# A change to a kernel

A Trainium2 kernel in raw Bass. Each change is traced through the code before it is run; then its result is given, and at the end why.

## The inputs

From the reference program:

~~~python
D_MODEL = 1024
BATCH = 1
SEQ = 256
DEPTH = 1
HEAD_DIM = 64
SWA_Q_HEADS = 8
SWA_KV_HEADS = 2
SWA_GROUP = SWA_Q_HEADS // SWA_KV_HEADS
WINDOW = 128
FOX_HEADS = 4
MLA_HEADS = 4
MLA_Q_RANK = 256
MLA_KV_RANK = 128
MLA_NOPE_DIM = 64
MLA_ROPE_DIM = 32
MLA_V_DIM = 64
ROPE_THETA = 10000.0
REL_BUCKETS = 32
REL_MAX_DIST = 128
D_FF = 2816
CONV_WIDTH = 3
Q_BLOCK = 128
EPS = 1e-6
NEG_INF = -1e30
SWA_WIDTH = SWA_Q_HEADS * HEAD_DIM
FOX_WIDTH = FOX_HEADS * HEAD_DIM
MLA_WIDTH = MLA_HEADS * MLA_V_DIM
MIX_WIDTH = SWA_WIDTH + FOX_WIDTH + MLA_WIDTH
SWA_COLS = (SWA_Q_HEADS + 2 * SWA_KV_HEADS) * HEAD_DIM
FOX_COLS = 3 * FOX_HEADS * HEAD_DIM + FOX_HEADS
MLA_COLS = MLA_Q_RANK + MLA_KV_RANK + MLA_ROPE_DIM
IN_COLS = SWA_COLS + FOX_COLS + MLA_COLS
MLA_QK_DIM = MLA_NOPE_DIM + MLA_ROPE_DIM
GLA_HEADS = 4
GLA_DK = 64
GLA_DV = 128
GLA_KEY_W = GLA_HEADS * GLA_DK
GLA_VAL_W = GLA_HEADS * GLA_DV
GLA_GATE_RANK = 16
GLA_GATE_NORMALIZER = 16.0
GLA_CHUNK = 64
def setup_inputs(seed=0):
    out = dict(first_inputs(seed))
    for name, value in second_inputs(seed + 1).items():
        if name != "x":
            out[name + "_2"] = value
    return out
def setup_inputs(seed=0):
    import zlib
    import numpy as np
    out = dict(_drawn_inputs(seed))
    spreads = {}
    factors = {'swa_sinks': 3.383,
     'b_alpha_2': 4.084,
     'gla_norm_g_2': 3.243,
     'pool_scale_2': 3.422,
     'b_router_group_2': 17.685,
     'b_router_expert_2': 27.131,
     'norm2_g_2': 2.881}
    for name, (base, spread) in spreads.items():
        noise = np.random.default_rng([zlib.crc32(name.encode()), seed]).standard_normal(out[name].shape)
        drawn = base * np.exp(spread * noise) if base else spread * noise
        out[name] = __import__('jax').numpy.asarray(drawn.astype(out[name].dtype))
    for name, factor in factors.items():
        out[name] = (out[name] * factor).astype(out[name].dtype)
    return out
~~~

## The kernel

This version passes the check below. Parts that the changes do not touch are left out, as marked.

~~~python
import math
from contextlib import ExitStack
import numpy as np
import concourse.bass as bass
from concourse import mybir
from concourse.alu_op_type import AluOpType as ALU
P = 128
S = 256
TT = S // P
D = 1024
KD = D // P
HD = 64
SWA_HEADS, SWA_KV, FOX_HEADS, MLA_HEADS = 8, 2, 4, 4
# ... lines 14 to 17 left out
MLA_QK = NOPE + ROPE
# ... lines 19 to 23 left out
FF_TILES = D_FF // P
# ... lines 25 to 34 left out
EXPERTS = GROUPS * PER_GROUP
# ... lines 36 to 38 left out
CH = 32
# ... lines 40 to 43 left out
HALF_K = KD // 2
NORM_PARTS = (2, 4, 2, 2, 2, 2, 2, 2, 2, 8, 2, 1, 1)
WHOLE = (2, 3, 4)
FINAL = 11
# ... lines 48 to 64 left out
LEFT = D // 2
# ... lines 66 to 101 left out
class Chain:
    def __init__(self, engine, sem):
        self.engine, self.sem, self.n, self.extra = engine, sem, 0, 0
    def mark(self, instruction):
        instruction.then_inc(self.sem, 1)
        self.n += 1
    def sync(self):
        self.engine.wait_ge(self.sem, self.n + self.extra)
# ... lines 110 to 112 left out
def build(nc, x_in, units_in, const_in, vec_in, rows_in, small_in, bias_in, out):
# ... lines 114 to 116 left out
    MUL, ADD, SUB, MAX, MIN, EQ, GT = ALU.mult, ALU.add, ALU.subtract, ALU.max, ALU.min, ALU.is_equal, ALU.is_gt
    ds = bass.ds
    mm = nc.tensor.matmul
    ctx = ExitStack()
    with ctx:
        def sb(name, shape, dt=fp32):
            return ctx.enter_context(nc.sbuf_tensor(name, shape, dt))
        def sem(name):
# ... lines 125 to 128 left out
        with nc.sbuf_tensor("rows", [P, RC.size], fp32) as rows:
# ... lines 130 to 134 left out
        X = sb("X", [P, TT, D])
        with nc.sbuf_tensor("HN", [P, TT, D], fp32) as HN:
            pass
        third_high = sb("third_high", [P, UNIT], f32r)
        with nc.sbuf_tensor("HT", [P, KD, S], fp32) as HT:
            pass
        XW = sb("xw", [P, 2, KD, CH])
# ... lines 142 to 145 left out
        rstd = sb("rstd", [P, len(NORM_PARTS), 8])
# ... lines 147 to 153 left out
        psum = ctx.enter_context(nc.psum_tensor("psum", [P, 8, 512], fp32))
        with nc.sbuf_tensor("arena", [P, ARENA], fp32) as arena:
# ... lines 156 to 187 left out
        def r_(name):
            return rows[:, RC[name]]
        def s_(name):
            return small[:, SC[name]]
        ident, ones, tri, stri, btri = c_("ident"), c_("ones"), c_("tri"), c_("stri"), c_("btri")
# ... lines 193 to 267 left out
        with nc.sbuf_tensor("tables_ahead", [P, A.at], fp32):
            with nc.sbuf_tensor("slot_onehot", [P, TT, SLOTS], f32r) as PGR:
# ... lines 270 to 276 left out
        TW = A.tile((MORE + 1) * 2 * EXPERTS)
# ... lines 278 to 280 left out
        x_loaded, const_loaded, vec_loaded, rows_loaded, small_loaded = map(
            sem, ("x_loaded", "const_loaded", "vec_loaded", "rows_loaded", "small_loaded"))
        ident_loaded, second_loaded = sem("ident_loaded"), sem("second_loaded")
        unit_loaded = [sem(f"unit_loaded{i}") for i in range(RING)]
        unit_used = sem("unit_used")
        squares_summed, eps_added, rstd_ready = map(sem, ("squares_summed", "eps_added", "rstd_ready"))
        hn_dve, hn_act, tr_done, ht_dve, ht_act = map(sem, ("hn_dve", "hn_act", "tr_done", "ht_dve", "ht_act"))
        x_ready, y_done, t2_ready = sem("x_ready"), sem("y_done"), sem("t2_ready")
        half_done = sem("half_done")
        bias_loaded = sem("bias_loaded")
        evac_dve, evac_act = sem("evac_dve"), sem("evac_act")
        lat_hn, lat_tr, lat_ct, lat_up, q_split, qk_rot, qk_tr, qmt_sb, kmt_sb = map(
            sem, ("lat_hn", "lat_tr", "lat_ct", "lat_up", "q_split", "qk_rot", "qk_tr", "qmt_sb", "kmt_sb"))
        fz_ready, flog_ready, flf_ready, ft_sb, fq_sb, fk_sb, fox_pads = map(
            sem, ("fz_ready", "flog_ready", "flf_ready", "ft_sb", "fq_sb", "fk_sb", "fox_pads"))
        group_tr, gt_dve, gt_act = map(sem, ("group_tr", "gt_dve", "gt_act"))
        s_done, s_read, mx_ready, exp_done, pt_done, pt_sb, pv_done, o_sb = map(
            sem, ("s_done", "s_read", "mx_ready", "exp_done", "pt_done", "pt_sb", "pv_done", "o_sb"))
        hi_ready, lo_ready, ht_hi, ht_lo, af_parts = map(sem, ("hi_ready", "lo_ready", "ht_hi", "ht_lo", "af_parts"))
        tap_last, gate_conv, gelu_done, act_ready = map(
            sem, ("tap_last", "gate_conv", "gelu_done", "act_ready"))
        al_done, al_sb, z_done, z_abs, z_log, la_ready, bc_done, exps_done = map(
            sem, ("al_done", "al_sb", "z_done", "z_abs", "z_log", "la_ready", "bc_done", "exps_done"))
        rank_hi, rank_lo, ot_hi, ot_lo, yp_hi, yp_lo = map(
            sem, ("rank_hi", "rank_lo", "ot_hi", "ot_lo", "yp_hi", "yp_lo"))
        g_dve, g_act, kend_tr, kend_sb, v_sb, st_done, st_sb, inc_done, states_ready, o_done, ohn_ready = map(
            sem, ("g_dve", "g_act", "kend_tr", "kend_sb", "v_sb", "st_done", "st_sb", "inc_done",
                  "states_ready", "o_done", "ohn_ready"))
        merged_hi, merged_lo = sem("merged_hi"), sem("merged_lo")
        ot_tr, ot_sb, pool_in, pool_sums, pm_ready, pool_done, yp_sb, merged = map(
            sem, ("ot_tr", "ot_sb", "pool_in", "pool_sums", "pm_ready", "pool_done", "yp_sb", "merged"))
        lg_done, top_in, top_exp, m_ready, rank_done, pg_ready = map(
            sem, ("lg_done", "top_in", "top_exp", "m_ready", "rank_done", "pg_ready"))
        last_product = sem("last_product")
        total_ready, tasks_ready = sem("total_ready"), sem("tasks_ready")
        xs_done, xs_dve, xs_act = map(sem, ("xs_done", "xs_dve", "xs_act"))
        hn_hi, hn_lo = sem("hn_hi"), sem("hn_lo")
        table_in, table_done, table_sb = map(sem, ("table_in", "table_done", "table_sb"))
        pad_zero, starts_ready, xw_ready, sums_sb, folded, silu_done, ae_ready = map(
            sem, ("pad_zero", "starts_ready", "xw_ready", "sums_sb", "folded", "silu_done", "ae_ready"))
        y_hi, y_lo, scattered = map(sem, ("y_hi", "y_lo", "scattered"))
# ... lines 322 to 331 stand in the diff
        slots = [ring[:, k, :] for k in range(RING)]
        slot_loaded = list(unit_loaded)
        loaded_ahead = [len(range(k, U_EXP, RING)) for k in range(RING)]
        expert_slots = [(U_EXP + k) % RING for k in range(RING)] + list(range(RING, DEEP))
        slots += [more_units[:, k, :] for k in range(DEEP - RING - 2)] + [hn_space, rows_space]
        slot_loaded += [ident_loaded, vec_loaded, bias_loaded, const_loaded, small_loaded, rows_loaded]
        loaded_ahead += [1] * (DEEP - RING)
        def unit(engine, n, i=0):
            if n < U_EXP:
                engine.wait_ge(unit_loaded[n % RING], 16 * (n // RING + 1) + 16 * i)
                return ring[:, n % RING, :]
            at = expert_slots[(n - U_EXP) % DEEP]
            engine.wait_ge(slot_loaded[at], 16 * (loaded_ahead[at] + (n - U_EXP) // DEEP + 1) + 16 * i)
            return slots[at]
        def splits(n):
            return n - U_FFN + 1
        def gate_of(e):
            return U_EXP if e == 0 else U_EXP - 1 + 3 * e
        def down_of(e):
            return UNITS - 1 if e == EXPERTS - 1 else U_EXP + 4 + 3 * e
# ... lines 352 to 355 left out
        def split_hi(act, n, i=0):
            w = unit(act, n, i)
            if slot_free_at(n) is not None:
                act.wait_ge(unit_used, i * RING + slot_free_at(n))
            nc.scalar.activation(parts_slot(n)[0], w, ACT.Copy).then_inc(hi_ready, 1)
# ... lines 361 to 371 left out
        def _(sp):
            sp.dma_start(X[:, 0, :], x_in[:, 0, :]).then_inc(x_loaded, 16)
            sp.dma_start(X[:, 1, :], x_in[:, 1, :]).then_inc(second_loaded, 16)
            sp.dma_start(vec[:, :], vec_in).then_inc(vec_loaded, 16)
            for n in range(RING):
                sp.dma_start(ring[:, n, :], units_in[n]).then_inc(unit_loaded[n], 16)
                if n == 1:
                    sp.dma_start(rows[:, :], rows_in.to_broadcast([P, RC.size])).then_inc(rows_loaded, 16)
                    sp.dma_start(bias, bias_in).then_inc(bias_loaded, 16)
                if n == 3:
                    sp.dma_start(const[:, P:], const_in[:, P:]).then_inc(const_loaded, 16)
                    sp.dma_start(small[:, :], small_in).then_inc(small_loaded, 16)
            rounds = (U_EXP - RING) // RING
            with sp.Fori(0, rounds) as i:
                for k in range(RING):
                    sp.wait_ge(unit_used, i * RING + (k + 1))
                    sp.dma_start(ring[:, k, :], units_in[ds(i * RING + (RING + k), 1)]
                                 .rearrange("a p n -> p (a n)")).then_inc(unit_loaded[k], 16)
            for n in range(RING + rounds * RING, U_EXP):
                sp.wait_ge(unit_used, n - RING + 1)
                sp.dma_start(ring[:, n % RING, :], units_in[n]).then_inc(unit_loaded[n % RING], 16)
            for k in range(DEEP):
                at = expert_slots[k]
                if k < RING:
                    sp.wait_ge(unit_used, U_EXP + k - RING + 1)
                if k == DEEP - 1:
                    sp.wait_ge(xs_done, 8)
                sp.dma_start(slots[at], units_in[U_EXP + k]).then_inc(slot_loaded[at], 16)
            with sp.Fori(0, (UNITS - U_EXP) // DEEP - 1) as i:
                for k in range(DEEP):
                    at = expert_slots[k]
                    sp.wait_ge(unit_used, i * DEEP + (U_EXP + k + 1))
                    sp.dma_start(slots[at], units_in[ds(i * DEEP + (U_EXP + DEEP + k), 1)]
                                 .rearrange("a p n -> p (a n)")).then_inc(slot_loaded[at], 16)
            sp.wait_ge(total_ready, 1)
            total = sp.value_load(totali[0:1, 0:1], min_val=0, max_val=TASKS)
            with sp.If(total > 0):
                sp.wait_ge(tasks_ready, 1)
                with sp.Fori(0, total) as t:
                    sp.wait_ge(unit_used, t + UNITS)
                    for k in range(3):
                        u = sp.value_load(taski[0:1, ds(t + k * TASKS, 1)], min_val=0, max_val=UNITS - 1)
                        sp.dma_start(ring[:, k, :], units_in[ds(u, 1)]
# ... lines 415 to 423 stand in the diff
        def _(pe):
            busy_with = HT[:, :, :].rearrange("p a b -> p (a b)")
            def stay_busy(count, bank=0, data=busy_with, n=512):
                for _ in range(count):
                    mm(psum[:, bank, 0:n], ident, data[:, 0:n], start=True, stop=True)
            def transposes(stage):
                for tt in range(TT):
# ... lines 431 to 436 left out
                    src = X if stage == 4 else HN
                    for b in range(KD // 2):
                        for k in range(2):
                            at = k * S + tt * P
                            last = nc.tensor.transpose(psum[:, b, at:at + P],
                                                       src[:, tt, (2 * b + k) * P:(2 * b + k + 1) * P], ident)
# ... lines 443 to 447 left out
            def feature_quarter(bank, w, q, first=False):
                half = q // 2
                for k in range(4 * (q % 2), 4 * (q % 2) + 4):
                    if first and half == 0 and k % 2 == 0:
                        ht_ready(0, k)
                    last = mm(psum[:, bank, half * S:half * S + S], w[:, k * FF_CHUNK + half * P:k * FF_CHUNK + half * P + P],
                              HT[:, k, :], start=k == 0, stop=k == KD - 1)
                return last
            def token_quarter(bank, w, q, n=256):
                tt = q // 2
                for k in range(4 * (q % 2), 4 * (q % 2) + 4):
                    last = mm(psum[:, bank, tt * S:tt * S + n], HT[:, k, tt * P:(tt + 1) * P],
                              w[:, k * FF_CHUNK:k * FF_CHUNK + n], start=k == 0, stop=k == KD - 1)
                return last
            def key_value_unit(bank, w):
                for q in range(2):
                    feature_quarter(bank, w, q, first=True)
                for tt in range(TT):
                    for k in range(KD):
                        last = mm(psum[:, bank, S + tt * P:S + (tt + 1) * P], HT[:, k, tt * P:(tt + 1) * P],
                                  w[:, k * FF_CHUNK + P:k * FF_CHUNK + 2 * P], start=k == 0, stop=k == KD - 1)
                return last
            def rows_out(n0, count, lhs, ready=None):
                for j in range(count):
                    if ready is not None:
                        pe.wait_ge(ready, max(j + 1, 2))
                    w = unit(pe, n0 + j)
                    for kk in range(2):
                        for tt in range(TT):
                            for n in range(2):
                                last = mm(psum[:, 4 + 2 * tt + n, :], lhs[:, 2 * j + kk, tt * P:(tt + 1) * P],
# ... lines 479 to 483 left out
            stay_busy(3, 4, X[:, 0, :], 256)
            transposes(0)
            def logits(s):
                if s >= 2:
                    pe.wait_ge(s_read, s - 1)
                for qb in range(TT):
# ... lines 490 to 500 left out
                    last = mm(o, l, r, start=True, stop=True)
# ... lines 502 to 510 left out
            def values(s):
# ... lines 512 to 524 left out
                mm(o[:, HD:P], PT[:, s % 2, 2, :], v[1], start=False, stop=True).then_inc(pv_done, 1)
# ... lines 526 to 537 left out
            key_value_unit(4, unit(pe, U_PROJ)).then_inc(unit_used, 1)
# ... lines 539 to 599 left out
            mm(psum[:, 7, :], CKT[:, 0:P], s_("ukv"), start=True, stop=True).then_inc(lat_up, 1)
# ... lines 601 to 608 left out
            mm(psum[:, 4, :], CKT[:, P:S], s_("ukv"), start=True, stop=True).then_inc(lat_up, 1)
# ... lines 610 to 877 left out
            for tt in range(TT):
                for k in range(KD):
                    if tt == 0 and k % 2 == 0:
                        ht_ready(4, k)
                    last = mm(psum[:, 4, tt * NR:(tt + 1) * NR], HT[:, k, tt * P:(tt + 1) * P], wr[:, k, :],
# ... lines 883 to 887 left out
            mm(psum[:, 5, 2 * EXPERTS:4 * EXPERTS], ones, both, start=True, stop=True)
            mm(psum[:, 5, 0:2 * EXPERTS], stri, both, start=True, stop=True).then_inc(rank_done, 1)
# ... lines 890 to 892 left out
            for g in range(8):
# ... lines 894 to 897 left out
                for bank, m, slots in gathered(g):
                    for tt in range(TT):
                        for part in (HNH, HNL):
                            last = mm(bank, part[:, tt, m * P:(m + 1) * P], PGR[:, tt, slots],
                                      start=tt == 0 and part is HNH, stop=tt == TT - 1 and part is HNL)
                last.then_inc(xs_done, 1)
            def expert_up(x, w, ks):
                for k in ks:
                    a, r = k % HALF_K * 2 * D_EXP, CH * (k % QUADS)
                    last = mm(psum[r:r + CH, 0, :], x[:, k, :], w[:, a:a + 2 * D_EXP], start=k < QUADS,
                              stop=k >= KD - QUADS)
                return last
            def expert_fold():
                for b in range(4):
                    last = mm(psum[:, 1, b * CH:(b + 1) * CH], TS[:, b * P:(b + 1) * P], c_("fold"), start=True,
                              stop=True)
                return last
            def expert_down(w, banks=(2, 2), at=0, size=512):
                for n in range(2):
                    for f in range(2):
                        a, r = f * D + n * 512 + at, (2 * n + f) * CH
                        last = mm(psum[r:r + CH, banks[n], 0:size], AE[:, f, :], w[:, a:a + size], start=True, stop=True)
                return last
            def scatter(par, tt, bank, first=False, final=False, columns=slice(0, 512)):
                for part in range(2):
                    for n in range(2):
                        rows_of = slice(n * HD, (n + 1) * HD)
                        last = mm(psum[:, bank + n, columns], W[rows_of, par, tt * P:(tt + 1) * P],
                                  YH[rows_of, par, part * 512 + columns.start:part * 512 + columns.stop],
                                  start=first and part == 0, stop=final and part == 1)
                return last
            def table(bank, at):
                for tt in range(TT):
                    for a in range(TOP_K):
                        last = mm(psum[:, bank, at:at + 2 * EXPERTS], RH[:, tt, a, :], RW[:, tt, a, :],
                                  start=tt == 0 and a == 0, stop=tt == TT - 1 and a == TOP_K - 1)
                return last
            def experts(e, i=0):
                x = XW[:, (e + 1) % 2]
                pe.wait_ge(xw_ready, i * TURN + (e + 2))
                pe.wait_ge(sums_sb, i * TURN + (e + 1))
                for g in range(2):
                    expert_up(x, unit(pe, gate_of(e + 1) + g, i), range(g * HALF_K, (g + 1) * HALF_K)
                              ).then_inc(unit_used, 1)
                if e == 0:
                    pe.wait_ge(table_sb, 1)
                w = unit(pe, down_of(e), i)
                pe.wait_ge(ae_ready, i * TURN + (e + 1))
                if e >= 1:
                    pe.wait_ge(y_lo, i * TURN + e)
                expert_down(w).then_inc(unit_used, 1)
                if e >= 1:
                    for tt in range(TT):
                        last = scatter((e - 1) % 2, tt, 4 + 2 * tt, first=e == 1)
                    last.then_inc(scattered, 1)
                pe.wait_ge(sums_sb, i * TURN + (e + 2))
                expert_fold().then_inc(folded, 1)
            pe.wait_ge(xs_act, 4)
            pe.wait_ge(xw_ready, 1)
            for g in range(2):
                expert_up(XW[:, 0], unit(pe, U_EXP + g), range(g * HALF_K, (g + 1) * HALF_K)).then_inc(unit_used, 1)
            pe.wait_ge(table_in, 1)
            pe.wait_ge(xs_dve, 3)
            pe.wait_ge(xs_act, 5)
            table(3, 0).then_inc(table_done, 1)
            pe.wait_ge(sums_sb, 1)
            expert_fold().then_inc(folded, 1)
            for e in range(4):
                experts(e)
# ... lines 967 to 975 stand in the diff
                expert_down(w, (n, n), n * 256, 256).then_inc(last_down, 1)
            pe.wait_ge(y_lo, EXPERTS - 1)
            for tt in range(TT):
                last = scatter((last_e - 1) % 2, tt, 4 + 2 * tt)
            last.then_inc(scattered, 1)
            for n in range(2):
                pe.wait_ge(last_lo, n + 2)
                for tt in range(TT):
                    last = scatter(last_e % 2, tt, 4 + 2 * tt, final=n == 1, columns=slice(n * 256, (n + 1) * 256))
                    if n == 1:
                        last.then_inc(y_done, 1)
            pe.nop().then_inc(unit_used, 1)
            pe.wait_ge(total_ready, 1)
            total = pe.value_load(totali[0:1, 0:1], min_val=0, max_val=TASKS)
            with pe.If(total > 0):
                for c in range(1, MORE + 1):
                    pe.wait_ge(more_in, c)
                    table(1, 2 * P).then_inc(more_table, 1)
                with pe.Fori(0, total) as t:
                    pe.wait_ge(more_loaded, t * 48 + 48)
                    pe.wait_ge(more_xw, t + 1)
                    for g in range(2):
                        last = expert_up(XWT, ring[:, g, :], range(g * HALF_K, (g + 1) * HALF_K))
                    last.then_inc(more_up, 1)
                    pe.wait_ge(tasks_ready, 1)
                    pe.wait_ge(more_sums, t + 1)
                    expert_fold().then_inc(more_fold, 1)
                    pe.wait_ge(more_ae, t + 1)
# ... lines 1004 to 1011 stand in the diff
        def _(act):
            step = Chain(act, act_steps)
            def mean_squares(event, parts, ready=None):
                assert len(parts) == NORM_PARTS[event]
                at = D
                for n, part in enumerate(parts):
                    if ready is not None:
                        act.wait_ge(x_ready, ready + n)
                    if event == 0:
                        act.wait_ge((x_loaded, second_loaded)[n], 16)
                    size = part.free_size()
                    if at + size > D:
                        if event + n > 0:
                            act.wait_ge(squares_summed, parts_before(event) + n)
                        at = 0
                    nc.scalar.activation(junk[:, at:at + size], part, ACT.Square, scale=size ** -0.5,
                                         accum_out=ms[:, event, n:n + 1]).then_inc(squares_summed, 1)
                    at += size
            def norm(event, ready=None):
                mean_squares(event, [X[:, tt, :] for tt in range(TT)], ready)
                scale_right(event)
            def scale_right(event):
                act.wait_ge(rstd_ready, roots_before(event) + 2)
                right = slice(LEFT, D)
                nc.scalar.activation(HN[:, 1, right], X[:, 1, right], ACT.Copy, scale=rstd[:, event, 1:2]).then_inc(hn_act, 1)
            def branch_squares(event, tt):
                act.wait_ge(squares_summed, parts_before(event) + tt)
                nc.scalar.activation(junk[:, :], psum[:, 4 + 2 * tt:6 + 2 * tt, :].rearrange("p a b -> p (a b)"), ACT.Square,
                                     scale=D ** -0.5, accum_out=ms[:, event, tt:tt + 1]).then_inc(squares_summed, 1)
            def take_transposes(stage, gain):
                for b in (1, 3):
# ... lines 1043 to 1045 left out
                    else:
                        for k in range(2):
                            last = nc.scalar.activation(HT[:, 2 * b + k, :], psum[:, b, k * S:(k + 1) * S], ACT.Copy,
                                                        scale=v_(gain, 2 * b + k))
                    last.then_inc(ht_act, 1)
            def copy(out_, in_):
                return nc.scalar.activation(out_, in_, ACT.Copy)
            act.dma_start(ident, const_in[:, CC["ident"]]).then_inc(ident_loaded, 16)
# ... lines 1054 to 1067 left out
            def group_squares(event, groups):
                act.wait_ge(o_sb, groups)
                mean_squares(event, [O[:, tt, GROUP_SPANS[event]] for tt in range(TT)])
            def group_scale(event):
                act.wait_ge(rstd_ready, roots_before(event + 1))
                nc.scalar.activation(HN[:, 1, GROUP_SPANS[event]], O[:, 1, GROUP_SPANS[event]], ACT.Copy,
                                     scale=rstd[:, event, 1:2]).then_inc(hn_act, 1)
            def group_gain(k, bank, half):
                return nc.scalar.activation(MIXT[:, k, :], psum[:, bank, half * S:(half + 1) * S], ACT.Copy,
                                            scale=v_("group", k))
# ... lines 1078 to 1091 left out
            mean_squares(1, [*(proj_bank(6)[:, tt, :] for tt in range(TT)), *(CK[:, tt, 0:P] for tt in range(TT))])
            act.wait_ge(fz_ready, 1)
            step(nc.scalar.activation(fexp, fabs, ACT.Exp, scale=-1.0))
# ... lines 1095 to 1152 left out
            def high_tokens(stage, gain):
                for b in range(KD // 2):
                    act.wait_ge(tr_done, 4 * (stage - (stage >= 2)) + b + 1)
                    for k in range(2):
                        last = nc.scalar.activation(HTH[:, 2 * b + k, :], psum[:, b, k * S:(k + 1) * S], ACT.Copy,
                                                    scale=v_(gain, 2 * b + k))
# ... lines 1159 to 1181 left out
            def taps(c, used):
# ... lines 1183 to 1185 left out
                for g in range(2):
                    for f in range(2):
                        at = 2 * c + g * FF_TILES + f
                        last = nc.scalar.activation(
                            U[:, c % 2, 2 * g + f, :], psum[:, 2 * (c % 2) + g, f * S:(f + 1) * S], ACT.Identity,
                            bias=vec[:, cb + at:cb + at + 1],
                            scale=vec[:, c0 + 2 * 2 * FF_TILES + at:c0 + 2 * 2 * FF_TILES + at + 1])
# ... lines 1193 to 1257 left out
            for dst, first in ((SG, 8), (SP, 12)):
                for j in range(4):
                    split_hi(act, U_GLA + first + j + 2)
                    act.wait_ge(unit_used, U_GLA + first + j + 1)
# ... lines 1262 to 1278 left out
            mean_squares(10, [X[:, tt, :] for tt in range(TT)], 5)
            take_transposes(4, None)
            for tt in range(TT):
                act.wait_ge(rstd_ready, roots_before(10) + tt + 1)
                nc.scalar.activation(HNH[:, tt, :], X[:, tt, :], ACT.Copy, scale=rstd[:, 10, tt:tt + 1]
# ... lines 1284 to 1288 left out
            act.wait_ge(squares_summed, parts_before(FINAL))
            step(nc.scalar.activation(junk[:, 0:1], v_("norm2", 0), ACT.Silu))
            def take_gathered(g):
                act.wait_ge(xs_done, g + 1)
                for bank, m, slots in gathered(g):
                    last = nc.scalar.activation(XS[:, m, slots], bank, ACT.Copy, scale=v_("norm2", m))
# ... lines 1295 to 1299 left out
            copy(XW[:, 0], XS[:, :, 0:CH]).then_inc(xw_ready, 1)
# ... lines 1301 to 1304 left out
            def take_window(e, i=0):
                at = act.value_load(starti[0:1, ds(i * TURN + e, 1)], min_val=0, max_val=SLOTS)
                window(XW[:, e % 2], at).then_inc(xw_ready, 1)
            def sums(e, i=0):
                act.wait_ge(unit_used, i * DEEP + (gate_of(e) + 2))
                if e >= 1:
                    act.wait_ge(folded, i * TURN + e)
                copy(TS, psum[:, 0, :]).then_inc(sums_sb, 1)
            def gate_silu():
                return nc.scalar.activation(SL, psum[:, 1, 0:2 * CH].rearrange("p (f n) -> p f n", f=2), ACT.Silu)
            def silu(e, i=0):
                act.wait_ge(folded, i * TURN + (e + 1))
                if e >= 1:
                    act.wait_ge(ae_ready, i * TURN + e)
                gate_silu().then_inc(silu_done, 1)
            def high_results(par, weight):
                return nc.scalar.activation(YH[:, par, 0:512], psum[:, 2, :], ACT.Copy, scale=TW[:, ds(weight, 1)])
            def results(e, i=0):
                if e == 0:
                    act.wait_ge(table_sb, 1)
                act.wait_ge(unit_used, i * DEEP + (down_of(e) + 1))
                if e >= 2:
                    act.wait_ge(scattered, i * TURN + (e - 1))
                high_results(e % 2, i * TURN + (EXPERTS + e)).then_inc(y_hi, 1)
            def experts(e, i=0):
                sums(e + 1, i)
                results(e, i)
                if e < EXPERTS - 2:
                    take_window(e + 2, i)
                silu(e + 1, i)
            act.wait_ge(pad_zero, 1)
            act.wait_ge(xs_dve, 3)
            act.wait_ge(xs_act, 5)
            act.wait_ge(starts_ready, 1)
            take_window(1)
            sums(0)
            silu(0)
            for e in range(4):
                experts(e)
# ... lines 1344 to 1351 stand in the diff
                nc.scalar.activation(YH[:, (EXPERTS - 1) % 2, n * 256:(n + 1) * 256], psum[:, n, 0:256], ACT.Copy,
                                     scale=TW[:, 2 * EXPERTS - 1:2 * EXPERTS]).then_inc(last_hi, 1)
            act.wait_ge(total_ready, 1)
            total = act.value_load(totali[0:1, 0:1], min_val=0, max_val=TASKS)
            with act.If(total > 0):
                act.wait_ge(tasks_ready, 1)
                act.wait_ge(more_table_sb, MORE)
                with act.Fori(0, total) as t:
                    at = act.value_load(taski[0:1, ds(t + 3 * TASKS, 1)], min_val=0, max_val=SLOTS)
                    column = act.value_load(taski[0:1, ds(t + 4 * TASKS, 1)], min_val=0,
                                            max_val=(2 * MORE + 1) * EXPERTS - 1)
                    window(XWT, at).then_inc(more_xw, 1)
                    act.wait_ge(more_up, t + 1)
                    copy(TS, psum[:, 0, :]).then_inc(more_sums, 1)
                    act.wait_ge(more_fold, t + 1)
# ... lines 1367 to 1380 stand in the diff
            pool.wait_ge(pool_steps, 1)
            steps = 1
            def inverse_roots(event):
                n = NORM_PARTS[event] // roots_of(event)
                for k in range(roots_of(event)):
                    pool.wait_ge(eps_added, roots_before(event) + k + 1)
                    nc.gpsimd.tensor_tensor(rstd[:, event, k * n:(k + 1) * n], mse[:, event, k * n:(k + 1) * n],
                                            neghalf[:, 0:n], ALU.pow).then_inc(rstd_ready, 1)
            for event in range(7):
                inverse_roots(event)
            def activations(c, i=0):
                pool.wait_ge(gelu_done, i * 2 + (c + 1))
                pool.wait_ge(up_conv, i * 2 + (c + 1))
                up = U[:, c % 2, 2:4, :]
                nc.gpsimd.tensor_tensor(AF[:, c % 2], G[:, c % 2], up, MUL).then_inc(af_parts, 1)
                nc.gpsimd.tensor_tensor(AFH[:, c % 2], G[:, c % 2], up, MUL).then_inc(af_parts, 1)
                pool.wait_ge(af_parts, i * 4 + 2 * (c + 1))
                nc.gpsimd.tensor_tensor(AFL[:, c % 2], AF[:, c % 2], AFH[:, c % 2].bitcast(fp32), SUB
                                        ).then_inc(act_ready, 1)
# ... lines 1400 to 1407 left out
            for n, (dst, src, g) in enumerate(((PA, UP, 0), (PB, PA, 1), (PA, PB, 2), (PB, PA, 3))):
                shift = 1 << n
                last = nc.gpsimd.tensor_tensor(dst[:, g:, t0:], src[:, g:, t0:], src[:, g:, t0 - shift:PAD + S - shift],
                                               ADD)
# ... lines 1412 to 1421 left out
        def _(dve):
            step = Chain(dve, dve_steps)
            V_ = nc.vector
            tt_op, ts_op, stt = V_.tensor_tensor, V_.tensor_scalar, V_.scalar_tensor_tensor
            def add_eps(event):
                n = NORM_PARTS[event] // roots_of(event)
                for a in range(0, NORM_PARTS[event], n):
                    dve.wait_ge(squares_summed, parts_before(event) + a + n)
                    ts_op(mse[:, event, a:a + n], ms[:, event, a:a + n], EPS, None, ADD).then_inc(eps_added, 1)
            def roots_ready(event, n=None):
                dve.wait_ge(rstd_ready, roots_before(event) + (n or roots_of(event)))
            def add_eps_of(event, tt):
                dve.wait_ge(squares_summed, parts_before(event) + tt + 1)
                ts_op(mse[:, event, tt:tt + 1], ms[:, event, tt:tt + 1], EPS, None, ADD).then_inc(eps_added, 1)
            def scale(event, tt, columns=slice(0, D)):
                roots_ready(event, tt + 1)
                ts_op(HN[:, tt, columns], X[:, tt, columns], rstd[:, event, tt:tt + 1], None, MUL).then_inc(hn_dve, 1)
# ... lines 1439 to 1448 left out
            def branch_part(event, row, tt):
                roots_ready(event, tt + 1)
                stt(T2[:, tt, :], psum[:, 4 + 2 * tt:6 + 2 * tt, :].rearrange("p a b -> p (a b)"),
                    rstd[:, event, tt:tt + 1], r_(row), MUL, MUL).then_inc(t2_ready, 1)
            def add_part(event, tt):
                dve.wait_ge(t2_ready, 2 * (event == 7) + tt + 1)
                tt_op(X[:, tt, :], X[:, tt, :], T2[:, tt, :], ADD).then_inc(x_ready, 1)
# ... lines 1456 to 1481 left out
            def maxima(s):
# ... lines 1483 to 1491 left out
                scale = MLA_QK ** -0.5 if SWA_HEADS <= s < SWA_HEADS + MLA_HEADS else HD ** -0.5
                stt(b[:, 1:P + S + 1], psum[:, s % 2, 0:P + S], scale, bias[:, s, :] if s < SWA_HEADS else causal,
                    MUL, ADD).then_inc(s_read, 1)
                dve.wait_ge(s_read, s + 1)
                V_.tensor_reduce(nmax[:, s, 0:1], b[:, 0:P + 1], AX.X, MAX, negate=True)
                V_.tensor_reduce(nmax[:, s, 1:2], b[:, P + 1:P + S + 2], AX.X, MAX, negate=True).then_inc(mx_ready, 1)
# ... lines 1498 to 1522 left out
            stt(fabs, fz, -1.0, fz, MUL, MAX).then_inc(fz_ready, 1)
# ... lines 1524 to 1532 left out
            stt(FE[:, :, 0:P:32], fz, 0.0, flog, MIN, SUB).then_inc(flf_ready, 1)
# ... lines 1534 to 1676 left out
            stt(zabs, z2, -1.0, z2, MUL, MAX).then_inc(z_abs, 1)
# ... lines 1678 to 1752 left out
            def merge(j, hf):
# ... lines 1754 to 1757 left out
                tt_op(HT[:, m:m + 2, :], T1a, T1b, ADD).then_inc(merged, 1)
# ... lines 1759 to 1821 left out
            tt_op(M, OH1, OH2, ADD).then_inc(m_ready, 1)
# ... lines 1823 to 1847 left out
            for tt in range(TT):
                last = stt(PGR[:, tt, :], iota, d2[:, tt:tt + 1], PGR[:, tt, :].bitcast(fp32), EQ, ADD)
            last.then_inc(pg_ready, 1)
            V_.tensor_copy(starti[:, :], START).then_inc(starts_ready, 1)
            for a, (oh, rank, weight) in enumerate(((OH1, r1, w1), (OH2, r2, w2))):
                step(tt_op(PR, oh, RN, MUL))
                step(V_.tensor_reduce(rank, PR, AX.X, ADD))
# ... lines 1855 to 1873 left out
            def count_passes():
                step(tt_op(by_pass(MF), cnt_j, pass_of, GT))
                step(V_.tensor_reduce(total_f, MF, AX.X, ADD))
                V_.tensor_copy(totali[:, :], total_f).then_inc(total_ready, 1)
            def list_passes():
                step.mark(V_.memset(onesrow, 1.0))
                step(tt_op(by_pass(MS), start_j, pass_of, ADD))
                step(V_.tensor_tensor_scan(MC, onesrow, MF, 0.0, MUL, ADD))
                step(tt_op(MB, MC, MF, SUB))
                half = TASKS // 2
                for h in range(2):
# ... lines 1885 to 1887 left out
                    for k, v in enumerate((c_("expert_of"), c_("pass_of"), MS)):
                        step(tt_op(TMUL, TOH, v.unsqueeze(1).to_broadcast(shape), MUL))
                        step(V_.tensor_reduce(LIST[:, k, at], TMUL, AX.X, ADD))
                expert, first_slot = LIST[:, 0, :], LIST[:, 1, :]
                step(ts_op(TASK[:, 0, :], expert, 0.0, U_EXP - 1.0, EQ, ADD))
                step(stt(TASK[:, 0, :], expert, 3.0, TASK[:, 0, :], MUL, ADD))
                step(ts_op(TASK[:, 1, :], TASK[:, 0, :], 1.0, None, ADD))
                step(ts_op(TASK[:, 2, :], expert, EXPERTS - 1.0, -2.0, EQ, MUL))
                step(stt(TASK[:, 2, :], expert, 3.0, TASK[:, 2, :], MUL, ADD))
                step(ts_op(TASK[:, 2, :], TASK[:, 2, :], U_EXP + 4.0, None, ADD))
                step(V_.tensor_copy(TASK[:, 3, :], LIST[:, 2, :]))
                step(stt(TASK[:, 4, :], first_slot, 2.0 * EXPERTS / CH, expert, MUL, ADD))
# ... lines 1900 to 1902 left out
            def low_results(par, column):
                return stt(YH[:, par, 512:], psum[:, 2, :], TW[:, ds(column + EXPERTS, 1)],
                           YH[:, par, 0:512].bitcast(fp32), MUL, SUB)
            def results(e, i=0):
                if e >= 2:
                    dve.wait_ge(scattered, i * TURN + (e - 1))
                tokens_of(e % 2, i * TURN + e)
                dve.wait_ge(y_hi, i * TURN + (e + 1))
                low_results(e % 2, i * TURN + e).then_inc(y_lo, 1)
            def gated():
                return tt_op(AE, SL, psum[:, 1, 2 * CH:4 * CH].rearrange("p (f n) -> p f n", f=2), MUL)
            def activations(e, i=0):
                dve.wait_ge(silu_done, i * TURN + (e + 1))
                if e >= 1:
                    dve.wait_ge(unit_used, i * DEEP + (down_of(e - 1) + 1))
                gated().then_inc(ae_ready, 1)
            def experts(e, i=0):
                results(e, i)
                activations(e + 1, i)
            dve.wait_ge(xs_done, 8)
            dve.wait_ge(table_done, 1)
            V_.tensor_copy(TW[:, 0:2 * EXPERTS], psum[:, 3, 0:2 * EXPERTS]).then_inc(table_sb, 1)
            dve.wait_ge(table_sb, 1)
            activations(0)
            for e in range(4):
                experts(e)
            count_passes()
# ... lines 1930 to 1937 stand in the diff
                dve.wait_ge(last_hi, n + 2)
                y = YH[:, (EXPERTS - 1) % 2, :]
                stt(y[:, 512 + n * 256:512 + (n + 1) * 256], psum[:, n, 0:256], TW[:, 2 * EXPERTS - 1:2 * EXPERTS],
                    y[:, n * 256:(n + 1) * 256].bitcast(fp32), MUL, SUB).then_inc(last_lo, 1)
            dve.wait_ge(total_ready, 1)
            total = dve.value_load(totali[0:1, 0:1], min_val=0, max_val=TASKS)
            with dve.If(total > 0):
                dve.wait_ge(y_done, TT)
                list_passes()
                for c in range(1, MORE + 1):
# ... lines 1948 to 1951 left out
                    last.then_inc(more_in, 1)
                    dve.wait_ge(more_table, c)
                    V_.tensor_copy(TW[:, c * 2 * EXPERTS:(c + 1) * 2 * EXPERTS], psum[:, 1, 2 * P:2 * P + 2 * EXPERTS]
                                   ).then_inc(more_table_sb, 1)
                dve.wait_ge(more_table_sb, MORE)
                with dve.Fori(0, total) as t:
                    column = dve.value_load(taski[0:1, ds(t + 4 * TASKS, 1)], min_val=0,
                                            max_val=(2 * MORE + 1) * EXPERTS - 1)
                    tokens_of(0, column)
                    dve.wait_ge(more_silu, t + 1)
# ... lines 1962 to 1984 stand in the diff
    c[:, CC["ident"]] = i == j
    c[:, CC["tri"]] = i <= j
    c[:, CC["ones"]] = 1
    c[:, CC["stri"]] = i < j
    c[:, CC["btri"]] = (i <= j) & (i // GLA_CHUNK == j // GLA_CHUNK)
    q = np.arange(P)[:, None]
    c[:, CC["causal"]] = np.where(np.concatenate([j <= q, np.arange(S)[None] <= q + P], 1), 0, np.float32(NEG))
# ... lines 1992 to 2028 left out
def kernel(**inputs):
# ... lines 2030 to 2060 left out
    halves = pairs.reshape(EXPERTS, 2, HALF_K, P, 2 * D_EXP).transpose(1, 0, 3, 2, 4).reshape(2, EXPERTS, P, UNIT)
# ... lines 2062 to 2095 left out
~~~

## The check

Each version is built for the chip and then run in the instruction-level simulator with its race detector on. The run must end, and the outputs must be finite and agree with the reference within bounds. A version can fail by a data race, a semaphore race, a deadlock, NaN or inf, wrong values, a read of memory that it has not written, or a refusal by the build. The simulator fills memory that was never written with NaN and refuses most reads of bytes that still belong to an earlier tile.

## Change 1, to the kernel above

~~~diff
--- before.py
+++ after.py
@@ -322,10 +322,10 @@
         more_loaded, more_xw, more_up, more_sums, more_fold, more_silu, more_ae, more_hi, more_lo, more_scattered = map(
             sem, ("more_loaded", "more_xw", "more_up", "more_sums", "more_fold", "more_silu", "more_ae", "more_hi",
                   "more_lo", "more_scattered"))
-        more_in, more_table, more_table_sb, more_added = map(
-            sem, ("more_in", "more_table", "more_table_sb", "more_added"))
+        more_in, more_table, more_table_sb = map(sem, ("more_in", "more_table", "more_table_sb"))
         last_down, last_hi, last_lo = sem("last_down"), sem("last_hi"), sem("last_lo")
-        final_rows, out_second, out_stored, final_x = map(sem, ("final_rows", "out_second", "out_stored", "final_x"))
+        more_done, last_rows, out_first, out_left, out_right, out_stored = map(
+            sem, ("more_done", "last_rows", "out_first", "out_left", "out_right", "out_stored"))
         up_conv, pool_zero = sem("up_conv"), sem("pool_zero")
         dve_steps, act_steps, pool_steps = sem("dve_steps"), sem("act_steps"), sem("pool_steps")
         block = ctx.enter_context(nc.Block())
@@ -415,9 +415,10 @@
                                      .rearrange("a p n -> p (a n)")).then_inc(more_loaded, 16)
                 sp.nop()
             sp.nop()
-            sp.wait_ge(final_rows, 2)
+            sp.wait_ge(out_first, 1)
             sp.dma_start(out[0], HN[:, 0, :]).then_inc(out_stored, 16)
-            sp.wait_ge(out_second, 1)
+            sp.wait_ge(out_left, 1)
+            sp.wait_ge(out_right, 1)
             sp.dma_start(out[1], HN[:, 1, :]).then_inc(out_stored, 16)
             sp.wait_ge(out_stored, 16 * TT)
         @block.tensor
@@ -967,9 +968,25 @@
             with pe.Fori(0, (EXPERTS - 8) // TURN) as i:
                 for e in range(4, 4 + TURN):
                     experts(e, i)
-            for e in range(EXPERTS - 4, EXPERTS - 1):
-                experts(e)
+            for tt in range(TT):
+                experts(EXPERTS - 4 + tt)
+                for n in range(2):
+                    mm(psum[:, 4 + 2 * tt + n, :], ident, X[:, tt, n * 512:(n + 1) * 512], start=False, stop=False)
             last_e = EXPERTS - 1
+            pe.wait_ge(xw_ready, EXPERTS)
+            pe.wait_ge(sums_sb, EXPERTS - 1)
+            for g in range(2):
+                expert_up(XW[:, last_e % 2], unit(pe, gate_of(last_e) + g), range(g * HALF_K, (g + 1) * HALF_K)
+                          ).then_inc(unit_used, 1)
+            pe.wait_ge(y_lo, EXPERTS - 2)
+            for tt in range(TT):
+                last = scatter((last_e - 2) % 2, tt, 4 + 2 * tt)
+            last.then_inc(scattered, 1)
+            pe.wait_ge(sums_sb, EXPERTS)
+            pe.wait_ge(ae_ready, EXPERTS - 1)
+            expert_fold().then_inc(folded, 1)
+            w = unit(pe, down_of(last_e - 1))
+            expert_down(w).then_inc(unit_used, 1)
             w = unit(pe, down_of(last_e))
             pe.wait_ge(ae_ready, EXPERTS)
             for n in range(2):
@@ -1004,8 +1021,8 @@
                     expert_down(ring[:, 2, :]).then_inc(unit_used, 1)
                     pe.wait_ge(more_lo, t + 1)
                     for tt in range(TT):
-                        scatter(0, tt, 2, first=True, final=True).then_inc(more_scattered, 1)
-                        pe.wait_ge(more_added, t * 2 + (tt + 1))
+                        last = scatter(0, tt, 4 + 2 * tt, final=True)
+                    last.then_inc(more_scattered, 1)
                 pe.nop()
             pe.nop()
         @block.scalar
@@ -1344,8 +1361,11 @@
             with act.Fori(0, (EXPERTS - 8) // TURN) as i:
                 for e in range(4, 4 + TURN):
                     experts(e, i)
-            for e in range(EXPERTS - 4, EXPERTS - 1):
+            for e in range(EXPERTS - 4, EXPERTS - 2):
                 experts(e)
+            sums(EXPERTS - 1)
+            silu(EXPERTS - 1)
+            results(EXPERTS - 2)
             act.wait_ge(scattered, EXPERTS - 2)
             for n in range(2):
                 act.wait_ge(last_down, n + 1)
@@ -1367,14 +1387,16 @@
                     gate_silu().then_inc(more_silu, 1)
                     act.wait_ge(unit_used, t + (UNITS + 1))
                     high_results(0, column + EXPERTS).then_inc(more_hi, 1)
+                act.wait_ge(more_done, 1)
                 act.nop()
             act.nop()
             for tt in range(TT):
-                act.wait_ge(final_x, tt + 1)
-                mean_squares(FINAL + tt, [X[:, tt, :]])
-            act.wait_ge(final_rows, 1)
+                act.wait_ge(y_done, tt + 1)
+                mean_squares(FINAL + tt, [psum[:, 4 + 2 * tt:6 + 2 * tt, :].rearrange("p a b -> p (a b)")])
+            act.wait_ge(last_rows, 1)
             act.wait_ge(rstd_ready, roots_before(FINAL + 2))
-            nc.scalar.activation(HN[:, 1, :], HN[:, 1, :], ACT.Copy, scale=rstd[:, FINAL + 1, 0:1]).then_inc(out_second, 1)
+            nc.scalar.activation(HN[:, 1, 0:LEFT], HN[:, 1, 0:LEFT], ACT.Copy, scale=rstd[:, FINAL + 1, 0:1]
+                                 ).then_inc(out_left, 1)
         @block.gpsimd
         def _(pool):
             nc.gpsimd.memset(neghalf[:, :], -0.5).then_inc(pool_steps, 1)
@@ -1930,8 +1952,10 @@
             with dve.Fori(0, (EXPERTS - 8) // TURN) as i:
                 for e in range(4, 4 + TURN):
                     experts(e, i)
-            for e in range(EXPERTS - 4, EXPERTS - 1):
+            for e in range(EXPERTS - 4, EXPERTS - 2):
                 experts(e)
+            activations(EXPERTS - 1)
+            results(EXPERTS - 2)
             dve.wait_ge(scattered, EXPERTS - 2)
             tokens_of((EXPERTS - 1) % 2, EXPERTS - 1)
             for n in range(2):
@@ -1962,23 +1986,20 @@
                     gated().then_inc(more_ae, 1)
                     dve.wait_ge(more_hi, t + 1)
                     low_results(0, column).then_inc(more_lo, 1)
-                    for tt in range(TT):
-                        dve.wait_ge(more_scattered, t * 2 + (tt + 1))
-                        tt_op(X[:, tt, :], X[:, tt, :], psum[:, 2:4, :].rearrange("p a b -> p (a b)"), ADD
-                              ).then_inc(more_added, 1)
-                    dve.wait_ge(more_added, t * 2 + 2)
+                    dve.wait_ge(more_scattered, t + 1)
+                dve.nop().then_inc(more_done, 1)
                 dve.nop()
             dve.nop()
-            for tt in range(TT):
-                dve.wait_ge(y_done, tt + 1)
-                tt_op(X[:, tt, :], X[:, tt, :], psum[:, 4 + 2 * tt:6 + 2 * tt, :].rearrange("p a b -> p (a b)"), ADD
-                      ).then_inc(final_x, 1)
+            dve.wait_ge(y_done, 2)
+            tt_op(HN[:, 1, 0:LEFT], psum[:, 6, :], r_("final")[:, 0:LEFT], MUL).then_inc(last_rows, 1)
             add_eps(FINAL)
-            dve.wait_ge(final_x, 2)
-            tt_op(HN[:, 1, :], X[:, 1, :], r_("final"), MUL).then_inc(final_rows, 1)
+            roots_ready(FINAL)
+            stt(HN[:, 0, :], psum[:, 4:6, :].rearrange("p a b -> p (a b)"), rstd[:, FINAL, 0:1], r_("final"), MUL, MUL
+                ).then_inc(out_first, 1)
             add_eps(FINAL + 1)
-            roots_ready(FINAL)
-            stt(HN[:, 0, :], X[:, 0, :], rstd[:, FINAL, 0:1], r_("final"), MUL, MUL).then_inc(final_rows, 1)
+            roots_ready(FINAL + 1)
+            stt(HN[:, 1, LEFT:], psum[:, 7, :], rstd[:, FINAL + 1, 0:1], r_("final")[:, LEFT:], MUL, MUL
+                ).then_inc(out_right, 1)
 def constants():
     c = np.zeros((P, CC.size), np.float32)
     i, j = np.arange(P)[:, None], np.arange(P)[None, :]
~~~

### Trace

1. The diff, in order.
- Semaphores: `more_added`, `final_rows`, `out_second` and `final_x` go. `more_done`, `last_rows`, `out_first`, `out_left` and `out_right` come.
- SP: the output stores wait on the new names.
- PE main: X is added into PSUM banks 4 to 7 by an identity matmul after experts E-4 and E-3 (E = EXPERTS). Expert E-2 is written out in a new order.
- PE extra passes: scatter goes to banks 4 to 7 instead of 2 and 3, with one `more_scattered` per pass.
- ACT and DVE: the last round is reordered.
- ACT tail: squares are read from PSUM, and half of row tile 1 is scaled in place.
- DVE tail: HN is formed from banks 4 to 7 with no X addition.

2. Do the identity matmuls accumulate? `scatter(..., first=e == 1)` sets start on part 0 in banks 4 to 7, with M=128, so every quadrant's bits are set there. `mm(psum[:, 4 + 2 * tt + n, :], ident, X[...], start=False, stop=False)` then adds, as the Trainium skill's PSUM page states for a matmul without `first_mm`. Output is 512 fp32, one bank. X and `ident` are both fp32, and `stay_busy` already pairs such operands. X is complete: `src = X if stage == 4` shows PE consuming it, ordered by waits in lines left out, and no printed line after that writes X now that the DVE additions are removed. The old sum X + psum is the same sum.

3. Do row tiles collide in a bank? Scatter sends `rows_of` 0-63 to `bank` and 64-127 to `bank + n` with n=1, so each half keeps its own bank. The identity matmul uses all rows, so it shares rows with both halves. The tensor engine page says matmuls start and complete in program order. No other engine reads banks 4 to 7 between the first scatter and `y_done`.

4. Counts for the PE's written-out round. After `experts(E-3)`: folded is E-1, scattered is E-3, and fold E-2 has been issued.
- `xw_ready >= E`: ACT's `experts(E-3)` still takes window E-1, since E-3 < E-2.
- `sums_sb >= E-1`: ACT's `sums(E-2)` in `experts(E-3)`. Bank 0 is free.
- Up of gate_of(E-1) = U_EXP+3E-4 and the next unit, then down_of(E-2) = U_EXP+3E-2. Unit order is unchanged, so `unit_used` counts hold.
- `y_lo >= E-2` comes from DVE `results(E-3)`. The scatter uses parity (E-3)%2, the right expert, and scattered becomes E-2.
- `sums_sb >= E` needs ACT `sums(E-1)`, which waits on the gate units and folded E-1, both present. `ae_ready >= E-1` means DVE has finished reading bank 1 for E-2. The fold then raises folded to E.
- `expert_down` into bank 2 follows `y_lo >= E-2`, so `low_results(E-3)` has left bank 2, and AE holds E-2.

5. Is there a cycle among ACT, DVE and PE? ACT runs `sums(E-1)`, then `silu(E-1)` (folded E, ae_ready E-1), then `results(E-2)` (unit_used down_of(E-2)+1, scattered E-3). DVE runs `activations(E-1)` (silu_done E, unit_used for down E-2), then `results(E-2)` (y_hi E-1). PE's fold and down wait for none of these except `sums_sb` E, so the chain runs forward. SL is overwritten only after ae_ready E-1, and AE only after down(E-2). YH of parity (E-2)%2 was last read by scatter E-4, and scattered E-3 covers it. The last down writes banks 0 and 1 after `ae_ready >= E`, which follows the copy of bank 0 and both reads of bank 1. PE's `y_lo >= E-1` then scatters E-2. No cycle appears.

6. Extra passes, first trip t=0: PE waits `more_lo >= 1`, scatters into 4 to 7 with start False; on hardware the bits are still set, because the page says setting `last_mm` has no observable effect there. `more_scattered` becomes 1, and DVE waits `t + 1`. On a middle trip t=1, DVE `tokens_of(0)` follows `more_scattered >= 1`. ACT's YH write waits `unit_used >= UNITS+2`, raised by down(1), which PE issues after scatter(0), and matmuls complete in order. Bank 2 is rewritten only after `more_lo` of the previous pass. On the last trip DVE waits for total, so `dve.nop().then_inc(more_done, 1)` follows the final scatter. The nop is sequencer-only, but it signals only that wait, not a DVE result. ACT waits `more_done` inside the same If, so neither branch strands it. The removed `more_added` waits have no printed user left.

7. Tail, memory. HN may alias an expert slot (`hn_space`, defined in left-out lines). DVE writes HN only after `y_done` 2, after every weight read. `last_rows` precedes ACT's in-place scale of columns 0:512; DVE writes 512:1024. SP sends tile 1 after `out_left` and `out_right`, and tile 0 after `out_first`. Each DVE instruction has one PSUM tensor, with rows in SBUF, so operands are legal.

8. Tail, semaphores. ACT's squares for FINAL and FINAL+1 raise `squares_summed`; DVE `add_eps` waits for each; Pool's roots for the last events are in lines left out, driven by `eps_added` in the same order as before. DVE waiting for `roots_ready(FINAL)` before `add_eps(FINAL + 1)` does not hold Pool's first root.

9. Tail, PSUM banks. With `y_done` 1, ACT reads 4 and 5 while PE writes 6 and 7: different banks. DVE's first read is `psum[:, 6, :]` after `y_done` 2. ACT's second square reads 6 and 7 after `y_done` 2 and its own first square. Does anything order those two? `last_rows` is waited for only later on ACT, so no semaphore does. Both are reads, so bytes cannot differ by order, but the PSUM page counts read against read as a collision when simultaneous.

10. How near is it? By the cycle table DVE's 512 elements take (120+512)/0.96, about 660 ns from `y_done` 2. ACT's first square takes about (172+1024)/1.2, near 1000 ns, from `y_done` 1. The gap between the two increments is four 256-column matmuls plus weight loads, a few hundred ns. The reads therefore come close and may just miss or slightly overlap. With extra passes both start together, and DVE is clear by some 340 ns. The other pairs are ordered: DVE on 4:6 follows `roots_ready(FINAL)`, hence ACT's first square; DVE on 7 follows ACT's second.

11. Weighing. The reordered round, the accumulation and the extra passes close by count. The riskiest access is the DVE read of bank 6 beside ACT's second square; no semaphore orders them, though ACT's preceding first square normally delays it, and neither writes PSUM. A bank conflict is the one plausible failure, ahead of wrong values. The forecast is a pass, with the X addition resting on the start flag set at `first=e == 1`.

Verdict before the run: it passes the check (chance of passing: 72 in 100).

### Result

The version failed with a data race.

~~~text
PsumBankConflict: PSUM bank conflict (core 0): Activation READ(psum) and the earlier DVE READ(psum) both use PSUM bank 6, partitions 0-31, and nothing orders them: the earlier instruction is DVE instruction #564 and engine Activation is only synchronized with DVE instructions through #563.
Prior Instruction I-6048 : DVE TensorTensor wait:S[y_done]>=2 out=[dt.float32@HN_set+1024:[[2048, 128], [1, 512]]] in=[dt.float32@psum_set+3072:[[4096, 128], [1, 512]], dt.float32@rows_set+2048:[[3376, 128], [1, 512]]] op=AluOpType.mult  update:S[last_rows]++1
Current Instruction I-4746 : ACT Activation wait:S[squares_summed]>=31 out=[dt.float32@junk_set:[[1024, 128], [1, 1024]], dt.float32@ms_set+96:[[104, 128], [1, 1]]] in=[dt.float32@psum_set+3072:[[4096, 128], [1, 1024]], 0, 0.03125, 0] func=ActivationFunctionType.Square  update:S[squares_summed]++1
~~~

## Trying a fix

Step 9 found this pair. I-6048 is the DVE `MUL` on `psum[:, 6, :]`. I-4746 is ACT's second square: offset 3072 is bank 6, and `squares_summed` 31 is `parts_before(FINAL + 1)`. A repair must order them; `last_rows` already marks DVE's read, so ACT should wait for it earlier.

~~~diff
--- before.py
+++ after.py
@@ -1393,6 +1393,7 @@
             for tt in range(TT):
                 act.wait_ge(y_done, tt + 1)
+                if tt == 1:
+                    act.wait_ge(last_rows, 1)
                 mean_squares(FINAL + tt, [psum[:, 4 + 2 * tt:6 + 2 * tt, :].rearrange("p a b -> p (a b)")])
-            act.wait_ge(last_rows, 1)
             act.wait_ge(rstd_ready, roots_before(FINAL + 2))
             nc.scalar.activation(HN[:, 1, 0:LEFT], HN[:, 1, 0:LEFT], ACT.Copy, scale=rstd[:, FINAL + 1, 0:1]
~~~

ACT's second square now follows DVE's completed read of bank 6. No cycle arises: that read needs only `y_done` 2, which PE raises alone. The moved wait still precedes the in-place scale of HN. DVE's reads of banks 4 and 5 follow the first square, and its read of bank 7 follows the second. No count changes. The remaining risk is a later fault in the final stores or in values, which the message stopped short of. Chance of passing: 91 in 100.

The patched version passed the check.

The run confirms that the patched version passes the simulator with its race detector; it was not run on a chip. The moved wait cures the fault, giving up only the overlap between DVE's bank 6 read and ACT's second square. The forecast's "needs only `y_done` 2" is not exact: with extra passes that read also follows DVE's passes, which use ACT's `more_hi`. ACT's part of them precedes its tail, so no cycle arises.

## Why change 1 failed

The rule comes from the checker's message, and the Trainium skill's PSUM page agrees: two engines on one bank and quadrant must be ordered, reads against reads included. Before change 1 the squares read X in SBUF behind `act.wait_ge(final_x, tt + 1)`, so ACT did not read these banks there.

A chip can be harmed: the page measured simultaneous ScalarE and VectorE reads raising `PSUM_COLLISION` (status 1004), mostly with wrong data. Whether these two overlap on a given execution was not measured.

The trace in hindsight. Step 9 found the exact pair, including that "`last_rows` is waited for only later on ACT", and quoted the right rule. Step 10 then weighed durations, and step 11 let "ACT's preceding first square normally delays it" outweigh the missing wait. The assumption was that unordered accesses fail only if they overlap in time. The check includes a race detector and lists a data race as a failure, so step 9's finding that no semaphore orders the pair was reason enough to forecast a failure.

The durations did not support the dismissal either. If the four 256-column matmuls run one after another at the warm rate, they take about 440 ns; adding DVE's 660 ns ends near 1100 ns after `y_done` 1, past the roughly 1000 ns at which the second square could start. Step 11's "neither writes PSUM" is no defence under the page's rule.

The recounts in steps 4 and 5, and the other bank pairs closed in step 10, hold, and the patched version's pass agrees with them.

To carry over. When a change adds or moves accesses to PSUM, require that every two accesses by different engines to one bank and quadrant are ordered, directly or through a chain of waits, two reads included. Estimated durations do not close the pair.
